# Rescheduling of the Y22 correction and of the transposed write-out in the turned part of the down projection

A Trainium2 kernel in Tile, reviewed for correctness before it was run.

## The reference

~~~python
import jax, jax.numpy as jnp
from jax import lax
import numpy as np
D_MODEL = 2048
BATCH = 1
SEQ = 512
DEPTH = 1
HEAD_DIM = 64
A_HEADS = 8
A_WIDTH = A_HEADS * HEAD_DIM
DILATED_PAIRS = ((128, 1), (512, 4), (2048, 16))
B_WIDTH = 512
CONV_WIDTH = 31
C_Q_HEADS = 16
C_KV_HEADS = 2
C_WIDTH = C_Q_HEADS * HEAD_DIM
C_WINDOW = 128
MIX_WIDTH = A_WIDTH + B_WIDTH + C_WIDTH
IN_WIDTHS = (A_WIDTH, A_WIDTH, A_WIDTH,
             B_WIDTH, B_WIDTH,
             C_WIDTH, C_KV_HEADS * HEAD_DIM, C_KV_HEADS * HEAD_DIM)
IN_WIDTH = sum(IN_WIDTHS)
D_FF = -(-(8 * D_MODEL) // (3 * 256)) * 256
BLOCK = 128
EPS = 1e-6
kernel_name = "hybrid_dilated_conformer_swa_sink_block"
def _rms_norm(x, g):
    xf = x.astype(jnp.float32)
    y = xf * lax.rsqrt(jnp.mean(xf * xf, axis=-1, keepdims=True) + EPS)
    return (y * g.astype(jnp.float32)).astype(x.dtype)
def _layer_norm(x, g, b):
    xf = x.astype(jnp.float32)
    mu = jnp.mean(xf, axis=-1, keepdims=True)
    var = jnp.mean(jnp.square(xf - mu), axis=-1, keepdims=True)
    y = (xf - mu) * lax.rsqrt(var + EPS)
    return (y * g.astype(jnp.float32) + b.astype(jnp.float32)).astype(x.dtype)
def _band_attention(q, k, v, max_dist, sinks=None):
    N, L, Hq, hd = q.shape
    Hk = k.shape[2]
    G = Hq // Hk
    blk = min(BLOCK, L)
    nb = -(-L // blk)
    Lp = nb * blk
    C = blk + max_dist
    qb = jnp.pad(q, ((0, 0), (0, Lp - L), (0, 0), (0, 0))).reshape(N, nb, blk, Hk, G, hd)
    kp = jnp.pad(k, ((0, 0), (max_dist, Lp - L), (0, 0), (0, 0)))
    vp = jnp.pad(v, ((0, 0), (max_dist, Lp - L), (0, 0), (0, 0)))
    idx = jnp.arange(nb)[:, None] * blk + jnp.arange(C)[None, :]
    kb = kp[:, idx]
    vb = vp[:, idx]
    s = jnp.einsum('nbqhgd,nbkhd->nbhgqk', qb, kb,
                   preferred_element_type=jnp.float32) * (hd ** -0.5)
    qpos = jnp.arange(nb)[:, None] * blk + jnp.arange(blk)[None, :]
    kpos = idx - max_dist
    dist = qpos[:, :, None] - kpos[:, None, :]
    valid = (dist >= 0) & (dist <= max_dist) & (kpos[:, None, :] >= 0)
    s = jnp.where(valid[None, :, None, None], s, -jnp.inf)
    m = jnp.max(s, axis=-1)
    if sinks is not None:
        sk = sinks.astype(jnp.float32).reshape(Hk, G)[None, None, :, :, None]
        m = jnp.maximum(m, sk)
    p = jnp.exp(s - m[..., None])
    denom = jnp.sum(p, axis=-1)
    if sinks is not None:
        denom = denom + jnp.exp(sk - m)
    o = jnp.einsum('nbhgqk,nbkhd->nbqhgd', p, vb.astype(jnp.float32))
    denom_t = jnp.transpose(denom, (0, 1, 4, 2, 3))
    o = o / denom_t[..., None]
    lse = jnp.transpose(m, (0, 1, 4, 2, 3)) + jnp.log(denom_t)
    o = o.reshape(N, Lp, Hq, hd)[:, :L]
    lse = lse.reshape(N, Lp, Hq)[:, :L]
    return o, lse
def _dilated_mixture(q, k, v):
    B, S, H, hd = q.shape
    outs, lses = [], []
    for (w, d) in DILATED_PAIRS:
        def to_res(t):
            return t.reshape(B, S // d, d, H, hd).transpose(0, 2, 1, 3, 4).reshape(B * d, S // d, H, hd)
        o, lse = _band_attention(to_res(q), to_res(k), to_res(v), w // d)
        outs.append(o.reshape(B, d, S // d, H, hd).transpose(0, 2, 1, 3, 4).reshape(B, S, H, hd))
        lses.append(lse.reshape(B, d, S // d, H).transpose(0, 2, 1, 3).reshape(B, S, H))
    wts = jax.nn.softmax(jnp.stack(lses, axis=0), axis=0)
    return jnp.einsum('cbsh,cbshd->bshd', wts, jnp.stack(outs, axis=0))
def _conformer_conv(u, gate, conv_w, conv_b, ln_g, ln_b):
    h = u * jax.nn.sigmoid(gate)
    C = h.shape[-1]
    y = lax.conv_general_dilated(h, conv_w[:, None, :].astype(h.dtype), window_strides=(1,),
                                 padding=[(CONV_WIDTH - 1, 0)],
                                 dimension_numbers=('NWC', 'WIO', 'NWC'),
                                 feature_group_count=C)
    y = y + conv_b
    return jax.nn.silu(_layer_norm(y, ln_g, ln_b))
def setup_inputs(seed: int = 0) -> dict:
    key = jax.random.key(seed)
    ks = jax.random.split(key, 17)
    f32 = jnp.float32
    nrm = lambda k, shp: jax.random.normal(k, shp, dtype=f32)
    return {
        "x": nrm(ks[0], (BATCH, SEQ, D_MODEL)),
        "norm1_g": 1.0 + 0.02 * nrm(ks[1], (DEPTH, D_MODEL)),
        "w_in": nrm(ks[2], (DEPTH, D_MODEL, IN_WIDTH)) * D_MODEL ** -0.5,
        "a_q_g": 1.0 + 0.02 * nrm(ks[3], (DEPTH, HEAD_DIM)),
        "a_k_g": 1.0 + 0.02 * nrm(ks[4], (DEPTH, HEAD_DIM)),
        "conv_w": nrm(ks[5], (DEPTH, CONV_WIDTH, B_WIDTH)) * CONV_WIDTH ** -0.5,
        "conv_b": 0.02 * nrm(ks[6], (DEPTH, B_WIDTH)),
        "conv_ln_g": 1.0 + 0.02 * nrm(ks[7], (DEPTH, B_WIDTH)),
        "conv_ln_b": 0.02 * nrm(ks[8], (DEPTH, B_WIDTH)),
        "c_q_g": 1.0 + 0.02 * nrm(ks[9], (DEPTH, HEAD_DIM)),
        "c_k_g": 1.0 + 0.02 * nrm(ks[10], (DEPTH, HEAD_DIM)),
        "c_sinks": 0.5 * nrm(ks[11], (DEPTH, C_Q_HEADS)),
        "w_out": nrm(ks[12], (DEPTH, MIX_WIDTH, D_MODEL)) * MIX_WIDTH ** -0.5,
        "norm2_g": 1.0 + 0.02 * nrm(ks[13], (DEPTH, D_MODEL)),
        "w_gate": nrm(ks[14], (DEPTH, D_MODEL, D_FF)) * D_MODEL ** -0.5,
        "w_up": nrm(ks[15], (DEPTH, D_MODEL, D_FF)) * D_MODEL ** -0.5,
        "w_down": nrm(ks[16], (DEPTH, D_FF, D_MODEL)) * D_FF ** -0.5,
    }
def reference(x, norm1_g, w_in, a_q_g, a_k_g, conv_w, conv_b, conv_ln_g, conv_ln_b,
              c_q_g, c_k_g, c_sinks, w_out, norm2_g, w_gate, w_up, w_down):
    B, S, _ = x.shape
    splits = [int(s) for s in np.cumsum(IN_WIDTHS)[:-1]]
    for l in range(DEPTH):
        h = _rms_norm(x, norm1_g[l])
        proj = h @ w_in[l]
        aq, ak, av, bu, bg, cq, ck, cv = jnp.split(proj, splits, axis=-1)
        aq = _rms_norm(aq.reshape(B, S, A_HEADS, HEAD_DIM), a_q_g[l])
        ak = _rms_norm(ak.reshape(B, S, A_HEADS, HEAD_DIM), a_k_g[l])
        av = av.reshape(B, S, A_HEADS, HEAD_DIM)
        out_a = _dilated_mixture(aq, ak, av).reshape(B, S, A_WIDTH)
        out_b = _conformer_conv(bu, bg, conv_w[l], conv_b[l], conv_ln_g[l], conv_ln_b[l])
        cq = _rms_norm(cq.reshape(B, S, C_Q_HEADS, HEAD_DIM), c_q_g[l])
        ck = _rms_norm(ck.reshape(B, S, C_KV_HEADS, HEAD_DIM), c_k_g[l])
        cv = cv.reshape(B, S, C_KV_HEADS, HEAD_DIM)
        out_c, _ = _band_attention(cq, ck, cv, C_WINDOW - 1, sinks=c_sinks[l])
        out_c = out_c.reshape(B, S, C_WIDTH)
        mix = jnp.concatenate([out_a.astype(x.dtype), out_b.astype(x.dtype),
                               out_c.astype(x.dtype)], axis=-1)
        x = x + mix @ w_out[l]
        h2 = _rms_norm(x, norm2_g[l])
        x = x + (jax.nn.silu(h2 @ w_gate[l]) * (h2 @ w_up[l])) @ w_down[l]
    return x
_drawn_inputs = setup_inputs
def setup_inputs(seed=0):
    import zlib
    import numpy as np
    out = dict(_drawn_inputs(seed))
    spreads = {}
    factors = {'norm1_g': 6.191,
     'a_q_g': 8.0,
     'a_k_g': 8.0,
     'conv_b': 17.287,
     'conv_ln_g': 35.366,
     'conv_ln_b': 36.42,
     'c_q_g': 8.0,
     'c_k_g': 8.0,
     'c_sinks': 200.0,
     'norm2_g': 12.438}
    for name, (base, spread) in spreads.items():
        noise = np.random.default_rng([zlib.crc32(name.encode()), seed]).standard_normal(out[name].shape)
        drawn = base * np.exp(spread * noise) if base else spread * noise
        out[name] = __import__('jax').numpy.asarray(drawn.astype(out[name].dtype))
    for name, factor in factors.items():
        out[name] = (out[name] * factor).astype(out[name].dtype)
    return out
~~~

## The kernel before

This version passed the check below.

Parts that the change does not touch are left out, as marked.

~~~python
from collections import defaultdict
from contextlib import ExitStack
import concourse.bass as bass
import concourse.tile as tile
from concourse import mybir
from concourse._compat import with_exitstack
from concourse.masks import make_identity
F32 = mybir.dt.float32
F32R = mybir.dt.float32r
I32 = mybir.dt.int32
AF = mybir.ActivationFunctionType
ALU = mybir.AluOpType
P = 128
T = 512
NT = T // P
D = 2048
KT = D // P
HD = 64
HALF = (slice(0, HD), slice(HD, 2 * HD))
EPS = 1e-6
BIG = -1.0e30
NF = 44
F_CHUNKS = [44]
N_IN = 30
HEAD4 = 4
TAPS = 31
NB = 4
OUT_ORDER = (list(range(16)), [n + o for n in range(6) for o in (0, 8)] + [6, 7, 14, 15])
TAP_TICKS = 1.72
WARM = 10
PAUSE_FROM, TAP_PAUSE = 202, 9
SQ, VD, TD, EV = 3, 4, 2, 1
C_TICKS = (1, 6, 2, 2, 2, 2, 5, 1, 3)
A_TICKS = (0, 8, 2, 1, 3, 1, 3, 1, 2)
PROJ = ("bu0 bg0 bu1 bg1 cv ck cq0 bu2 cq3 cq1 cq5 bu3 cq2 bg2 cq7 "
        "bg3 ak2 cq4 ak0 av0 cq6 aq0 ak1 av1 aq1 av2 aq2 ak3 av3 aq3").split()
ROWS = "c0 c1 c2 c4 c5 c3 c7 c6 a0 a1 b2 b1 b0 b3 a2 a3".split()
N_SLOTS = 67
N_WIDE = 4
COLUMN_BANKS = 2
SUMS_AT = {1: [(-4, -3, 0, 2)], 2: [(-5, -2, 1, 5), (-3, -1, 2, 6)]}
RAW_PLAIN = "22b sb 21 22a 11 sa 12".split()
RAW_BUFS = 7
RAW_EARLY = 5
SPLIT_BUFS = 3
X_AHEAD = 8
SPLIT_AHEAD = 2
ORDER = (5, 1, 7, 6, 2, 4, 3)
TH = T // 2
NJ = KT // 2
NP = NF // 2
GU_ORDER = [*range(1, 5), *range(6, NP), 0, 5]
STAY = (0, 5)
BY = 4
TURNED = 16
N_TURNED = 2 * TURNED // BY
N_DOWN = N_TURNED + 8
RINGS = {"22": ("22a", "x0", "22b"), "s": ("sa", "x1", "sb"), "21": ("21", "x2"), "1": ("11", "x3", "12")}
LAID = (5, 7, 6, 4, 3, 1, 2)
# ... lines 60 to 80 left out
def kernel_body(ctx: ExitStack, tc: tile.TileContext, xT, wi, wo, wgu, wd, cst_in, outT):
    nc = tc.nc
    cp = ctx.enter_context(tc.tile_pool(name="consts", bufs=1))
    wp = ctx.enter_context(tc.tile_pool(name="weights", bufs=1))
    sp = ctx.enter_context(tc.tile_pool(name="slots", bufs=N_SLOTS))
    xp = ctx.enter_context(tc.tile_pool(name="wide", bufs=1))
    ctx.enter_context(tc.manual_schedule())
    psum = {}
    def open_banks(**pools):
# ... lines 90 to 92 left out
        for name, bufs in pools.items():
            psum[name] = psum["stack"].enter_context(
                tc.tile_pool(name=f"{name}{len(pools)}", bufs=bufs, space=bass.MemoryType.PSUM))
    psum["tiles"] = ctx.enter_context(tc.tile_pool(name="tiles", bufs=COLUMN_BANKS, space=bass.MemoryType.PSUM))
    open_banks(banks=8 - COLUMN_BANKS)
    ticks = Ticks()
    def slot(name, dt=F32, cols=T):
        return sp.tile([P, cols], dt, name=name, tag="s")
    def wide(i, name, dt=F32):
        return xp.tile([P, 2 * T], dt, name=name, tag=f"x{i}")
    def bank(name, cols=T):
        return psum["banks"].tile([P, cols], F32, name=name, tag="b")
    def column(name):
        return psum["tiles"].tile([P, T], F32, name=name, tag="c")
    units = [wi[0][:, :T], wi[0][:, T:]] + [wi[u] for u in range(1, 2 * N_IN)]
    units += [wo[2 * n + half] for half in range(2) for n in OUT_ORDER[half]]
    entries, works = [], []
    sums = defaultdict(list)
    first_sum, opening = [], f"g{GU_ORDER[0]}"
    raws, held = {}, {}
    def take(buf, key, n=1024):
# ... lines 114 to 117 left out
        else:
            raws[key] = (wp.tile([P, 1024], F32, name=f"w{key}", tag=f"raw{buf}", bufs=1), n)
        return raws[key][0]
    def drop(key):
        for buf in [b for b, k in held.items() if k == key]:
            held.pop(buf)
        return raws.pop(key)
    for u, unit in enumerate(units):
        entries.append((RAW_PLAIN[u % RAW_BUFS], u, [unit]))
        works.append((u, True, nc.vector))
    def group(name, m, n, blocks):
# ... lines 129 to 132 left out
        def add(to, a, b, last=None):
            def go():
                if to == a:
                    out = raws[key[to]][0]
                else:
                    out = take("s" + "ab"[m], key[to], n)
                eng = nc.vector if name == opening and b == "11" and to == a == "s" else nc.gpsimd
                eng.tensor_add(out[:, :n], raws[key[a]][0][:, :n], raws[key[b]][0][:, :n])
                if last:
# ... lines 142 to 152 left out
    for p in GU_ORDER:
        for m in range(2):
            group(f"{'gu'[m]}{p}", m, 1024, {f"{i + 1}{k + 1}": [wgu[4 * (p + i * NP) + 2 * m + k]]
                                             for i in range(2) for k in range(2)})
    turn = defaultdict(int)
    def ring(kind):
        turn[kind] += 1
        return RINGS[kind][(turn[kind] - 1) % len(RINGS[kind])]
    def down_group(name, n, subs):
        u, many = len(works), len(subs)
# ... lines 163 to 170 left out
        def add(i, to, a, b, last=None):
            def go():
                out = raws[key[to, i]][0] if to == a else take(into[i], key[to, i], n)
                nc.gpsimd.tensor_add(out[:, :n], raws[key[a, i]][0][:, :n], raws[key[b, i]][0][:, :n])
                if last:
                    drop(key[last, i])
# ... lines 177 to 182 left out
        for k, last in (("s", False), ("11", False), ("21", True), ("s", False), ("12", True), ("22", True), ("s", True)):
            works.extend((key[k, i], last, None) for i in range(many))
    def down_block(n, half, first, count, tiles=1):
        return [bass.AP(tensor=wd.tensor, offset=wd.offset + (n * P * NF + half * NP + first) * P,
                        ap=[[NF * P, P], *([[P * NF * P, tiles]] if tiles > 1 else ()), [1, count * P]])]
    for t in range(N_DOWN):
# ... lines 189 to 197 left out
    def pump(limit):
        while at["entry"] < len(entries) and len(raws) < limit and entries[at["entry"]][0] not in held:
            buf, key, parts = entries[at["entry"]]
            (part,) = parts
            n = part.shape[-1] * (part.shape[1] if len(part.shape) == 3 else 1)
            t = take(buf, key, n)[:, :n]
            nc.sync.dma_start(t if len(part.shape) == 2 else t.rearrange("p (n c) -> p n c", n=part.shape[1]), part)
            at["entry"] += 1
    def split_up_to(i):
        while at["split"] <= min(i, len(works) - 1):
# ... lines 208 to 210 left out
            hi = wp.tile([P, 1024], F32R, name=f"wh{u}", tag="hi", bufs=SPLIT_BUFS)
            lo = wp.tile([P, 1024], F32R, name=f"wl{u}", tag="lo", bufs=SPLIT_BUFS)
# ... lines 213 to 216 left out
            else:
                near = psum["high"].tile([P, 1024], F32R, name=f"wn{u}", tag="h")
# ... lines 219 to 237 left out
    cst = cp.tile([P, C_ALL], F32, name="cst")
# ... lines 239 to 249 left out
    nhalf = cp.tile([P, 8], F32, name="nhalf")
    nc.vector.memset(nhalf, -0.5)
    early = cp.tile([P, 1], F32, name="early")
    nc.scalar.activation(early, nhalf[:, :1], AF.Square)
    ident = cp.tile([P, P], F32, name="ident")
    make_identity(nc, ident)
    ones = cp.tile([P, 1], F32, name="ones")
    nc.vector.memset(ones, 1.0)
    bones = cp.tile([P, 2], F32, name="bones")
# ... lines 259 to 271 left out
    def small(name, cols=NT):
        return cp.tile([P, cols], F32, name=name, tag="small", bufs=24)
# ... lines 274 to 276 left out
    gqk = cp.tile([P, 2], F32, name="gqk")
    nsink = cp.tile([P, 16], F32, name="nsink")
    di = slot("di", I32)
    nc.gpsimd.iota(di, pattern=[[-1, T]], base=3 * P, channel_multiplier=1)
    di2 = slot("di2", I32)
    nc.gpsimd.iota(di2[:, :2 * P], pattern=[[-1, 2 * P]], base=P, channel_multiplier=1)
    def masks():
        df, m4, r = slot("df"), slot("m4", I32), slot("r")
# ... lines 285 to 308 left out
    def scaled(x, g, tag, k):
# ... lines 310 to 316 left out
        return hi, lo
    def add_square(acc, x, k, tag, eng=nc.gpsimd):
        if k == 0:
            nc.scalar.activation(acc, x, AF.Square)
# ... lines 321 to 324 left out
    def token_scale(acc, n, name, b=None):
# ... lines 326 to 328 left out
        nc.vector.tensor_scalar(v, b, 1.0 / n, EPS, op0=ALU.mult, op1=ALU.add)
        nc.gpsimd.tensor_tensor(r, v, nhalf[:, :NT], op=ALU.pow)
        return v, r
    g4 = [(column if j < COLUMN_BANKS - 1 else bank)(f"in{j}") for j in range(HEAD4)]
# ... lines 333 to 355 left out
    c64 = cp.tile([P, NT], F32, name="c64")
# ... lines 357 to 360 left out
    def project(name):
        b = column(name)
        for half in range(2):
            wh, wl = next_unit()
            for kk in range(8):
                k = 8 * half + kk
                s = slice(kk * P, (kk + 1) * P)
                mm3(b, wh[:, s], wl[:, s], h_hi[k], h_lo[k], k == 0, k == KT - 1)
# ... lines 369 to 378 left out
    def glu(j, bg):
        t = slot(f"bg{j}")
        nc.vector.tensor_mul(t, bg, r1b)
        nc.scalar.activation(t, t, AF.Sigmoid)
        nc.gpsimd.tensor_mul(hconv[j], hconv[j], t)
    def tap(j, i):
        w = TAPS - 1 - i
# ... lines 386 to 416 left out
    def ln_out(mix):
# ... lines 418 to 420 left out
        for j in range(NB):
            nc.scalar.activation(yconv[j], yconv[j], AF.Silu, bias=col(C_LB + j), scale=col(C_LG + j))
            mix[f"b{j}"] = yconv[j]
        for n, name in enumerate(r for r in ROWS if r[0] == "b"):
            ticks.after(1 + n, split_mix, name)
    def head_scales(b, name, then):
# ... lines 427 to 437 left out
        def total(sq):
            v = cp.tile([P, NT, 2], F32, name=name + "v", tag="hsv", bufs=3)
# ... lines 440 to 443 left out
        def power(v):
            r = cp.tile([P, NT, 2], F32, name=name + "r", tag="hsr", bufs=4)
            nc.gpsimd.tensor_tensor(r, v, nhalf.rearrange("p (a b) -> p a b", b=2), op=ALU.pow)
            then(r)
        ticks.after(SQ, flip)
# ... lines 449 to 466 left out
    def do_k(box, b, name, gi):
# ... lines 468 to 497 left out
        def low():
            for h, (hi, lo) in enumerate(box["k"]):
                nc.vector.tensor_sub(lo, both[h], hi.bitcast(F32))
    def do_v(box, b, name):
# ... lines 502 to 513 left out
        def low(src):
            for h, v in enumerate(box["v"]):
                nc.vector.tensor_sub(v[:, :, 1 - h], src[:, :, h], v[:, :, h].bitcast(F32))
        box["v at"] = ticks.now + VD + 3
        ticks.after(VD, flip)
    UNITS = {
# ... lines 520 to 522 left out
    TBANKS = {
# ... lines 524 to 527 left out
    def attention(kind, box, mix, mi, heads):
# ... lines 529 to 534 left out
        def head(h):
            es = {}
            d = cp.tile([P, 4, NT], F32, name=f"{name}d{h}", tag="soft", bufs=6)
# ... lines 538 to 567 left out
            def norm(u):
# ... lines 569 to 577 left out
                for i, k0, n, o in us[u]:
                    nc.gpsimd.tensor_scalar(e[:, o:o + n], e[:, o:o + n], rd[:, i:i + 1], None, op0=ALU.mult)
            ph, pl = {}, {}
            def block(i, j):
                for u, un in enumerate(us):
                    for ii, k0, n, o in un:
                        if ii == i:
# ... lines 585 to 601 left out
            def weigh():
                b = bank(f"{name}o{h}")
                vals = box["v"][h]
                first = True
                for t, tb in enumerate(TBANKS[kind]):
                    o = 0
                    for j, i0, i1 in tb:
# ... lines 609 to 658 left out
    taps = [(j, i) for j in range(NB) for i in range(TAPS)]
    for n, (j, i) in enumerate(taps):
        at_tap = 3 + int(n * TAP_TICKS)
        ticks.after(at_tap + TAP_PAUSE * (at_tap >= PAUSE_FROM), tap, j, i)
# ... lines 663 to 671 left out
    for name in PROJ[HEAD4:]:
        kind, what, j = name[0], name[1], name[2:]
        if name == PROJ[-1]:
            for n, row in enumerate(ROWS[:2]):
                ticks.after(4 + n, split_mix, row)
        b = project(name)
# ... lines 678 to 717 left out
    h2, tops = {}, {}
    def residual(n, b, half):
        if half == 0:
            t = x2[n] = xr.pop(n)
            nc.vector.tensor_add(t, t, b)
# ... lines 723 to 741 left out
    def add_x2(n, sq):
        j = n % NJ
        eng = nc.gpsimd if n < KT - 2 else nc.vector
        if n < NJ:
            tops[j] = slot(f"ta{j}")
# ... lines 747 to 776 left out
    def first_two(*ns):
        two = [((bank if i else column)(f"o0_{n}"), *next_unit(SPLIT_AHEAD - i)) for i, n in enumerate(ns)]
        for k in range(8):
            row = ROWS[k]
# ... lines 781 to 786 left out
            ticks.tick()
        for i, n in enumerate(ns):
            residual(n, two[i][0], 0)
            load_x(i + 2)
    load_x(0)
    load_x(1)
    late.append(True)
    for half in range(2):
        for i, n in enumerate(OUT_ORDER[half]):
            if half == 0 and i < 2:
                if i == 0:
                    first_two(*OUT_ORDER[0][:2])
                continue
            if half == 1 and i == 2:
                ticks.drain()
                b = None
                open_banks(banks=4 - COLUMN_BANKS, high=2)
            b = column(f"o{half}_{n}")
            wh, wl = next_unit()
            if half == 1 and i == KT - 1:
                drop(first_sum[0][1])
            for kk in range(8):
                if half == 1 and i == KT - 2 and kk == 4:
                    first_sum[0][0]()
                k = 8 * half + kk
                row = ROWS[k]
                while row not in m_hi and row not in mix:
                    ticks.tick()
                split_rows(k)
                s = slice(kk * P, (kk + 1) * P)
                mm3(b, wh[:, s], wl[:, s], m_hi[row], m_lo[row], kk == 0, kk == 7)
                if kk % 4 == 3 or i == 0 or (half == 1 and n == KT - 1 and kk % 2):
                    ticks.tick()
            residual(n, b, half)
            if half == 0:
                load_x(i + 2)
                if i >= 8 and ROWS[i] in mix:
                    split_mix(ROWS[i])
        for row in ROWS[8 * half:8 * half + 8]:
            if half == 0:
                m_hi.pop(row), m_lo.pop(row)
    m_hi = m_lo = r1b = mult_a = bias_a = bias_c = None
    r2b = cp.tile([P, 3 * TH], F32, name="r2b")
    R_12, R_21, R_1, R_2 = r2b[:, :T], r2b[:, TH:], r2b[:, :TH], r2b[:, TH:T]
    n2 = {}
    outs = [(bank if i < 4 - COLUMN_BANKS else column)(f"out{i}") for i in range(4)]
    def norm2a():
        n2["b"] = psum["high"].tile([P, 1024], F32, name="n2s", tag="h")
        n2["r"] = token_scale(ssum2, D, "n2", n2["b"][:, :NT])[1]
    def norm2b():
        b = spread(n2["r"], "r2s", n2.pop("b")[:, T:])
        nc.scalar.copy(R_12, b)
        nc.scalar.copy(r2b[:, T:], b[:, :TH])
    acts = {}
    od = {p: tc.dram_tile([P, 7 * T], F32, name=f"od{p}") for p in range(NP)}
    evacs, extras = [], []
    flip = [1]
    def run(queue):
        for fn, *args in queue.pop(0) if queue else ():
            fn(*args)
    def later(n, fn, *args, queue=evacs):
        while len(queue) <= n:
            queue.append([])
        queue[n].append((fn, *args))
    class Block:
        def __init__(self, name, m):
            self.name = name
            self.banks = dict(zip((5, 1, 7, 6), outs if m == 0 else (outs[3], outs[1], outs[2], outs[0])))
            self.banks.update({3: self.banks[5], 4: self.banks[7], 2: self.banks[1]})
        def multiply(self, q, w, xs, first=0, last=True):
            wh, wl = w
            b = self.banks[q]
            at = [(x, slice(j * P, (j + 1) * P)) for j, x in enumerate(xs, first)]
            begin = first == 0 and q in (5, 1, 6, 7)
            for low in ((0, 1) if flip[0] else (1, 0)):
                for x, s in at:
                    out, lhs, rhs = (b[:, TH:], wl, x[:, :TH]) if low else (b, wh, x)
                    nc.tensor.matmul(out, lhs[:, s], rhs, start=begin, stop=last and low == flip[0] and x is xs[-1],
                                     skip_group_check=True)
                    begin = False
            flip[0] = 1 - flip[0]
            if last:
                later(0, self.done, q)
        def both(self, q, out):
            nc.vector.tensor_reduce(out, self.banks[q].rearrange("p (a b) -> p b a", a=2),
                                    axis=mybir.AxisListType.X, op=ALU.add)
        def add(self, q, out, first=None, sign=nc.vector.tensor_add):
            main, rest = halves(self.banks[q])
            sign(out, out if first is None else first, main)
            sign(out, out, rest)
    class Wide(Block):
        def __init__(self, p, m, gate):
            super().__init__(f"{'gu'[m]}{p}", m)
            self.p, self.gate = p, gate
        def done(self, q):
            if q == 1:
                self.u = slot(f"{self.name}u")
                self.u1, self.u2 = halves(self.u)
                self.both(1, self.u1)
            elif q == 7:
                self.l, self.r = slot(f"{self.name}l"), slot(f"{self.name}r")
                self.both(7, self.r[:, :TH])
                self.add(5, self.r[:, :TH], sign=nc.vector.tensor_sub)
            elif q == 6:
                self.add(6, self.u2, self.u1)
                nc.gpsimd.tensor_sub(self.r[:, :TH], self.r[:, :TH], self.u2)
            elif q == 2:
                self.both(2, self.r[:, TH:])
                self.finish(self.r, self.gate and self.gate.r)
            elif q == 4:
                c21 = self.l[:, TH:]
                main, rest = halves(self.banks[4])
                nc.vector.tensor_sub(c21, main, self.u2)
                nc.vector.tensor_add(c21, c21, rest)
            elif q == 3:
                self.add(3, self.l[:, :TH], self.u2)
                self.u = self.u1 = self.u2 = None
                self.finish(self.l, self.gate and self.gate.l)
                if self.gate:
                    for n, piece in ((0, self.sums1), (1, self.piece3), (3, self.piece1), (4, self.sums2),
                                     (6, self.piece2), (8, self.piece4)):
                        later(n, piece, queue=extras)
        def finish(self, t, gate):
            nc.gpsimd.tensor_mul(t, t, gate if gate is not None else R_21)
            if gate is None:
                later(0, nc.scalar.activation, t, t, AF.Silu, queue=extras)
                later(1, nc.gpsimd.tensor_mul, t, t, R_21, queue=extras)
        def sums1(self):
            self.gate = None
            self.ta, self.tb = slot(f"{self.name}ta"), slot(f"{self.name}tb")
            (c12, c21), (c22, c11), (n1, n3) = halves(self.l), halves(self.r), halves(self.ta)
            nc.gpsimd.tensor_sub(n1, c11, c12)
            nc.gpsimd.tensor_sub(n3, c12, c22)
        def sums2(self):
            (c12, c21), (c22, c11) = halves(self.l), halves(self.r)
            (n1, n3), (n2, n4) = halves(self.ta), halves(self.tb)
            nc.gpsimd.tensor_sub(n2, n3, c11)
            nc.gpsimd.tensor_add(n4, n2, c21)
        def piece(self, at, src):
            n = src.shape[-1] // TH
            near = psum["high"].tile([P, 1024], F32R, name=f"{self.name}n{at}", tag="h")[:, :n * TH]
            nc.scalar.copy(near, src)
            def tokens(ap, inner):
                return ap.rearrange(f"p ({inner}) -> p a b c", b=2, c=32) if self.p < TURNED else ap
            for k in range(n):
                q, s = LAID[at + k], slice(k * TH, (k + 1) * TH)
                t = slot(f"a{q}_{self.p}", F32R)
                nc.scalar.copy(tokens(t[:, :TH], "b a c"), tokens(src[:, s], "a b c"))
                nc.vector.tensor_sub(tokens(t[:, TH:], "b a c"), tokens(src[:, s], "a b c"),
                                     tokens(near[:, s].bitcast(F32), "a b c"))
                if self.p in STAY:
                    acts[q, self.p] = t
                else:
                    later(0, nc.sync.dma_start, od[self.p][:, (at + k) * T:(at + k + 1) * T], t.bitcast(F32),
                          queue=extras)
        def piece1(self):
            self.piece(0, self.ta)
        def piece2(self):
            self.piece(2, self.tb)
            self.ta = self.tb = None
        def piece3(self):
            self.piece(4, self.r)
        def piece4(self):
            self.piece(6, self.l[:, TH:])
            self.l = self.r = None
    y, sums_y = {}, {}
    yd = {n: tc.dram_tile([2, P, T], F32, name=f"yd{n}") for n in range(0, KT, 2)}
    def load_y(t):
        if N_TURNED <= t < N_DOWN:
            for n in (t - N_TURNED, t - N_TURNED + 8):
                y[n], x2[n] = slot(f"y{n}"), slot(f"x2_{n}")
                d = yd[n - n % 2]
                nc.sync.dma_start(y[n].rearrange("p (k a x) -> p k a x", k=2, a=4),
                                  bass.AP(tensor=d.tensor, offset=d.offset + n % 2 * P * 64,
                                          ap=[[64, P], [P * T, 2], [32 * T, 4], [1, 64]]))
                nc.sync.dma_start(x2[n], x2d[n])
    class Turned:
        def __init__(self, t):
            self.t, self.first, self.last = t, t < 2, t >= N_TURNED - 2
            self.at = 7 * t
            if self.first:
                sums_y[t % 2] = {}
            self.y = sums_y[t % 2]
            self.u = None
        def banks(self, i):
            k = (self.at + i) % 2
            return outs[2 * k:2 * k + 2]
        def multiply(self, i, sub, w, xs):
            wh, wl = (v.rearrange("p (n j d) -> p j n d", n=4, j=2) for v in w)
            to = [b.rearrange("p (n d) -> p n d", n=4) for b in self.banks(i)]
            lows, highs = slice(TH, T), slice(0, TH)
            todo = [(h, j, x[:, part], wh) for j, x in enumerate(xs) for part in (highs, lows) for h in range(2)]
            todo += [(h, j, x[:, highs], wl) for h in range(2) for j, x in enumerate(xs)]
            started = set()
            for n, (h, j, x, v) in enumerate(todo):
                nc.tensor.matmul(to[h], x[:, h * P:(h + 1) * P], v[:, j], start=sub == 0 and h not in started,
                                 stop=sub == 1 and n in (len(todo) - 1, len(todo) - 1 - len(xs)))
                started.add(h)
            if sub == 1:
                later(0, self.done, ORDER[i], self.banks(i))
        def pair(self, name):
            return [slot(f"{name}{h}") for h in range(2)]
        def done(self, q, banks):
            y, name = self.y, f"Y{self.t}"
            y11, y12, y21, y22 = (y.get(k) for k in ("11", "12", "21", "22"))
            for h, b in enumerate(banks):
                if q == 5:
                    if self.first:
                        for k in ("12", "22"):
                            y.setdefault(k, []).append(slot(f"{name}_{k}{h}"))
                        nc.scalar.copy(y["12"][h], b)
                        nc.scalar.mul(y["22"][h], b, -1.0)
                    else:
                        nc.vector.tensor_add(y12[h], y12[h], b)
                        nc.vector.tensor_sub(y22[h], y22[h], b)
                elif q == 1:
                    if self.first:
                        y.setdefault("11", []).append(slot(f"{name}_11{h}"))
                        nc.scalar.copy(y["11"][h], b)
                    else:
                        self.u = (self.u or []) + [slot(f"{name}u{h}")]
                        nc.scalar.copy(self.u[h], b)
                        nc.vector.tensor_add(y11[h], y11[h], b)
                elif q == 7:
                    if self.first:
                        y.setdefault("21", []).append(slot(f"{name}_21{h}"))
                        nc.scalar.copy(y["21"][h], b)
                    else:
                        nc.vector.tensor_add(y21[h], y21[h], b)
                    nc.vector.tensor_add(y22[h], y22[h], b)
                elif q == 6:
                    if self.first:
                        self.u = (self.u or []) + [slot(f"{name}u{h}")]
                        nc.vector.tensor_add(self.u[h], y11[h], b)
                    else:
                        nc.vector.tensor_add(self.u[h], self.u[h], b)
                else:
                    t = {2: y11, 4: y21, 3: y12}[q][h]
                    nc.vector.tensor_add(t, t, b)
            if q == 6:
                for t, op in ((y21, nc.gpsimd.tensor_sub), (y12, nc.gpsimd.tensor_add), (y22, nc.gpsimd.tensor_sub)):
                    for h in range(2):
                        op(t[h], t[h], self.u[h])
                self.u = None
            if self.last:
                for n, part in enumerate({2: (("11", 0), ("11", 1)), 4: (("21", 0), ("21", 1)),
                                          3: (("12", 0), ("12", 1), ("22", 0), ("22", 1))}.get(q, ())):
                    later(n // 2 if self.t % 2 == 0 else 1 + n, self.turn, *part, queue=extras)
        def turn(self, at, half):
            z = slot(f"z{self.t}_{at}{half}")
            to = z.rearrange("p (b h c) -> p b h c", b=8, h=2)
            for h in range(2):
                nc.vector.transpose(to[:, :, h], self.y[at][h][:, half * TH:(half + 1) * TH].rearrange("p (c b) -> p b c", b=8))
            n = 8 * (at[0] == "2") + 4 * (self.t % 2) + 2 * half
            later(0, nc.sync.dma_start, yd[n][int(at[1]) - 1], z, queue=extras)
            if half == 1:
                self.y.pop(at)
    class Down(Block):
        def __init__(self, t):
            super().__init__(f"d{t}", t % 2)
            self.n = t - N_TURNED
            self.tail = t == N_DOWN - 1
            pair = (self.n, self.n + 8)
            self.y1, self.y2 = [y.pop(n) for n in pair]
            for n, into in zip(pair, (self.y1, self.y2)):
                later(1, nc.gpsimd.tensor_add, into, into, x2.pop(n), queue=extras)
        def store(self, n, t, cols):
            def go():
                nc.sync.dma_start(outT[n][:, cols], t[:, cols])
            if self.tail:
                go()
            else:
                later(0, go, queue=extras)
        def done(self, q):
            one, two = slice(0, TH), slice(TH, T)
            if q == 1:
                self.u = slot(f"{self.name}u")
                self.u1, self.u2 = halves(self.u)
                self.both(1, self.u1)
            elif q == 7:
                self.add(7, self.y2[:, two])
                self.add(5, self.y2[:, two], sign=nc.vector.tensor_sub)
            elif q == 6:
                self.add(6, self.u2, self.u1)
                order = [(nc.gpsimd.tensor_sub, self.y2, two), (nc.gpsimd.tensor_sub, self.y2, one),
                         (nc.gpsimd.tensor_add, self.y1, two)]
                if self.tail:
                    order[:2] = order[1::-1]
                for op, t, cols in order:
                    op(t[:, cols], t[:, cols], self.u2)
                self.u = self.u1 = self.u2 = None
                self.store(self.n + 8, self.y2, two)
            elif q != 5:
                t, n, cols = {2: (self.y1, self.n, one), 4: (self.y2, self.n + 8, one), 3: (self.y1, self.n, two)}[q]
                self.add(q, t[:, cols])
                self.store(n, t, cols)
    def load_act(q, pairs):
        for j in pairs:
            if j in STAY:
                continue
            acts[q, j] = slot(f"a{q}_{j}", F32R)
            at = LAID.index(q)
            nc.sync.dma_start(acts[q, j].bitcast(F32), od[j][:, at * T:(at + 1) * T])
    blk = gate = None
    rest = [(q, j) for q in ORDER for j in range(TURNED, NP)]
    for buf in ("x1", "x3"):
        held[buf] = "ops"
    for g in range(2 * NP + N_DOWN):
        t = g - 2 * NP
        turned = 0 <= t < N_TURNED
        if t < 0:
            p, m = GU_ORDER[g // 2], g % 2
            blk = Wide(p, m, gate if m else None)
            gate = blk if m == 0 else None
        else:
            blk = (Turned if turned else Down)(t)
        for i, q in enumerate(ORDER):
            sums_now()
            run(evacs)
            for sub in range(BY // 2 if turned else 1):
                w = next_unit(SPLIT_AHEAD - (g == 0 and i == 2))
                if g == 0 and ticks.due:
                    for first in (0, NJ // 2):
                        blk.multiply(q, w, [ops[q, j] for j in range(first, first + NJ // 2)], first, first > 0)
                        ticks.tick()
                elif t < 0:
                    blk.multiply(q, w, [ops[q, j] for j in range(NJ)])
                elif turned:
                    first = BY * (t // 2) + 2 * sub
                    blk.multiply(i, sub, w, [acts[q, j] for j in range(first, first + 2)])
                else:
                    blk.multiply(q, w, [acts[q, j] for j in range(TURNED, NP)])
            if g == 0 and i in (2, 3):
                (norm2a, norm2b)[i - 2]()
            if t == -2 and i in (3, 6):
                load_act(ORDER[i // 6], range(BY))
            if t == -1:
                for j in range(NJ):
                    ops.pop((q, j))
                if i == 1:
                    held.pop("x1"), held.pop("x3")
                    opening_ops.clear()
                if i < len(ORDER) - 2:
                    later(1 if i < len(ORDER) - 3 else 3, load_act, ORDER[i + 2], range(BY), queue=extras)
            elif turned and t % 2:
                first = BY * (t // 2)
                for j in range(first, first + BY):
                    acts.pop((q, j))
                first += BY
                if first < TURNED:
                    later(1, load_act, q, range(first, first + BY), queue=extras)
            if N_TURNED - 2 <= t < N_TURNED:
                n = 2 if t % 2 == 0 else 4
                for q2, j in rest[:n]:
                    later(1 if t % 2 else 0, load_act, q2, [j], queue=extras)
                del rest[:n]
            if i == 3:
                load_y(t + 1)
            run(extras)
    while evacs or extras:
        run(evacs)
        run(extras)
    ticks.drain()
def _layout(i):
    import numpy as np
    f = {k: np.asarray(v) for k, v in i.items()}
    x = f["x"][0]
    xT = np.ascontiguousarray(x.T).reshape(KT, P, T)
    w = f["w_in"][0].reshape(KT, P, -1)
    at = {"a": {"q": 0, "k": 512, "v": 1024}, "b": {"u": 1536, "g": 2048}, "c": {"k": 3584, "v": 3712}}
    tiles = []
    for name in PROJ:
        kind, what, j = name[0], name[1], int(name[2:] or 0)
        if kind + what == "cq":
            o = 2560 + HD * j
            tiles.append([*range(o, o + HD), *range(o + 8 * HD, o + 9 * HD)])
        else:
            o = at[kind][what] + P * j
            tiles.append(range(o, o + P))
    cols = np.concatenate([np.asarray(list(t)) for t in tiles])
    w = w[:, :, cols].reshape(KT, P, N_IN, P)
    head = w[:, :, :HEAD4].reshape(8, 2, P, HEAD4, P).transpose(0, 2, 1, 3, 4).reshape(8, P, 1024)
    rest = w[:, :, HEAD4:].reshape(2, 8, P, N_IN - HEAD4, P).transpose(3, 0, 2, 1, 4).reshape(-1, P, 1024)
    wi = np.concatenate([head, rest])
    rows = []
    for name in ROWS:
        kind, j = name[0], int(name[1:])
        if kind == "c":
            o = 1024 + HD * j
            rows += [*range(o, o + HD), *range(o + 8 * HD, o + 9 * HD)]
        else:
            o = (512 if kind == "b" else 0) + P * j
            rows += range(o, o + P)
    wo = f["w_out"][0][np.asarray(rows)].reshape(2, 8, P, KT, P)
    wo = np.ascontiguousarray(wo.transpose(3, 0, 2, 1, 4)).reshape(2 * KT, P, 1024)
    gu = [f[n][0].reshape(2, 8, P, NF, P).transpose(3, 0, 2, 1, 4) for n in ("w_gate", "w_up")]
    wgu = np.ascontiguousarray(np.stack(gu, axis=1)).reshape(4 * NF, P, 1024)
    wd, at = [], 0
    for n in F_CHUNKS:
        part = f["w_down"][0][at * P:(at + n) * P].reshape(n, P, KT, P)
        wd.append(part.transpose(2, 1, 0, 3).reshape(-1))
        at += n
    wd = np.concatenate(wd).reshape(NF * P, D)
    def per_channel(v, n):
        return v.reshape(n, P).T
    def per_dim(v):
        return np.tile(v, 2)[:, None]
    cst = np.concatenate([
# ... lines 1195 to 1202 left out
def kernel(**inputs):
# ... lines 1204 to 1208 left out
    args = [nc.dram_tensor(n, a.shape, mybir.dt.from_np(a.dtype), kind="ExternalInput").ap()
            for n, a in arrays.items()]
    out = nc.dram_tensor("out_T", (KT, P, T), F32, kind="ExternalOutput").ap()
# ... lines 1212 to 1217 left out
~~~

## The change

The change spreads GpSimd and VectorE work more evenly over the turned blocks of the down projection. The subtraction of `u` from the `22` sums leaves the burst after product 6 and runs two products later, since nothing needs that sum at once. In the last two blocks, a running counter `turns` places the eight transposes of each block. The even block issues most of them at once and holds back the two `22` halves, and the odd block issues them two or three steps apart.

~~~diff
--- before.py
+++ after.py
@@ -966,9 +966,9 @@
             self.at = 7 * t
             if self.first:
                 sums_y[t % 2] = {}
             self.y = sums_y[t % 2]
-            self.u = None
+            self.u, self.turns = None, 0
         def banks(self, i):
             k = (self.at + i) % 2
             return outs[2 * k:2 * k + 2]
         def multiply(self, i, sub, w, xs):
@@ -1023,16 +1023,20 @@
                 else:
                     t = {2: y11, 4: y21, 3: y12}[q][h]
                     nc.vector.tensor_add(t, t, b)
             if q == 6:
-                for t, op in ((y21, nc.gpsimd.tensor_sub), (y12, nc.gpsimd.tensor_add), (y22, nc.gpsimd.tensor_sub)):
+                for t, op in ((y21, nc.gpsimd.tensor_sub), (y12, nc.gpsimd.tensor_add)):
                     for h in range(2):
                         op(t[h], t[h], self.u[h])
+                for h in range(2):
+                    later(2, nc.gpsimd.tensor_sub, y22[h], y22[h], self.u[h], queue=extras)
                 self.u = None
             if self.last:
-                for n, part in enumerate({2: (("11", 0), ("11", 1)), 4: (("21", 0), ("21", 1)),
-                                          3: (("12", 0), ("12", 1), ("22", 0), ("22", 1))}.get(q, ())):
-                    later(n // 2 if self.t % 2 == 0 else 1 + n, self.turn, *part, queue=extras)
+                for part in {2: ("11",), 4: ("21",), 3: ("12", "22")}.get(q, ()):
+                    for half in range(2):
+                        n = 2 * self.turns if self.t % 2 else (0, 0, 0, 0, 0, 0, 2, 3)[self.turns]
+                        later(n, self.turn, part, half, queue=extras)
+                        self.turns += 1
         def turn(self, at, half):
             z = slot(f"z{self.t}_{at}{half}")
             to = z.rearrange("p (b h c) -> p b h c", b=8, h=2)
             for h in range(2):
~~~

## The check

The check is the build for the chip, then a run in the instruction-level simulator with its race detector on. The run must end, and the outputs must be finite and agree with the reference within bounds. The ways it can end:

A. it passes
B. a data race: two accesses to the same memory (SBUF, PSUM or DRAM) that nothing orders, a PSUM bank conflict among them
C. a semaphore race: a wait that different increments can meet, or an increment or clear that is not ordered with a wait and can change what the wait sees
D. deadlock or hang: instructions wait on each other for ever, whether the build finds the cycle, the simulator stops, or the run times out
E. NaN or inf turns up in an output or on the way
F. wrong values: finite, but they differ from the reference by more than the check allows
G. a read of memory that was never written or still holds another tile's data, or an access out of bounds
H. the build refuses the kernel: no space, an operand or instruction that the hardware rules do not allow, or a check of the builder such as low-precision accumulation
I. the chip stops the program with an error

## The review, before the run

**Time base.** Each step of the main loop runs `run(evacs)`, then the multiply, then `load_y(t + 1)` if `i == 3`, then `run(extras)`. `run` pops the head of the queue before it calls the entries. A `later(0, ..., queue=extras)` made in `done` therefore runs at the end of the same step. The same call made from inside an extra runs one step later. `done(q)` runs one step after its multiply. `N_TURNED` is 2·16//4 = 8, so the blocks with `last` are t=6 and t=7.

**Deferred `y22 -= u`.** `done(6)` runs at step 4, so the entry at offset 2 runs at the end of step 6 of the same block.
- In between, `done(2)` and `done(4)` touch only `y11` and `y21`, and `done(3)` afterwards touches only `y12`.
- The next write of this `y22` is `done(5)` of block t+2. The order of arithmetic on `y22` is unchanged.
- The queue entry keeps the `u` tiles alive after `self.u = None`. All operands are fp32 in SBUF, so the rule of the Trainium skill's PSUM page that GpSimd has no PSUM access is kept.

**PSUM.** Bank pairs still alternate by `(self.at + i) % 2`, and every read of them stays in `done`. This is safe.

**Counter.** The order is 11, 11, 21, 21, 12, 12, 22, 22, which gives indices 0 to 7 into an eight-entry tuple. `y.pop(at)` still follows half 1. This is safe.

**Slots (67).**
- At the end of t=6 there are 28 + 14 activations, 8 sums of the other parity, 6 sums still to turn, 2 `u` and up to 4 `z`, about 62.
- At t=7 step 3 there are 42 activations, 8 + 2 sums, 2 `u`, 4 tiles from `load_y` and about 2 `z`, about 60.
- The Down blocks, with the odd sums held longer, stay below that. No slot deadlock is visible.

**DRAM tiles `yd`, odd block t=7.** The last turn is at offset 14 from t=8 step 0, which is t=10 step 0, and its store is one step later. `yd[4]` and `yd[12]` are first read at t=11 step 3, and `yd[6]` and `yd[14]` at t=13 step 3. This is safe.

**DRAM tiles `yd`, even block t=6.** This is the place that deserves the least trust.
- `done(3)` of t=6 runs at t=7 step 0. `turn("22", 0)` now has offset 2, so it runs in the extras at the end of step 2.
- `turn` does not store at once. It queues `later(0, nc.sync.dma_start, yd[n][int(at[1]) - 1], z, queue=extras)`, which runs at the end of step 3. Here n = 8·1 + 4·0 + 2·0 = 8, so the store fills `yd[8][1]`.
- At t=7 step 3, `load_y(8)` is called before `run(extras)`. It loads `y[0]` and `y[8]`. For n=8 it reads `yd[8]` with `[P * T, 2]`, which covers both halves.
- The load is therefore issued before the store of `yd[8][1]`. The old offset was `n // 2` = 1, which put the turn at step 1 and the store at step 2, just in time.

Tile derives dependencies from code order, so it sees a write after a read and makes the store wait for the load. That closes the race suspicion and gives no cycle, but the load takes bytes that nothing has written. `yd[8]` itself has its storage, and `yd[8][0]` was stored at t=7 step 0. The bytes belong to the right tile, so this is not another tile's data.

Never-written memory holds NaN in the simulator. Columns 256 to 511 of `y[8]` become NaN. `Down(8)` adds `x2` to them, corrects them with products 7, 5, 1 and 6, and stores them to `outT[8]`.

The other early reads are in time: `yd[0]` is complete by step 1, and `yd[8][0]` by step 0. `turn("22", 1)` fills `yd[10]`, which is first read at t=9 step 3.

The defect is an unwritten read. The likely report is the NaN it carries, though a tool may name the read itself.

Chances: A 4%, B 4%, C 1%, D 3%, E 49%, F 6%, G 31%, H 1%, I 1%.

Forecast: E.

## The result

The version produced NaN or inf.

~~~text
NonfiniteError: yd8_5952 has 32768 nan elements, 50%
~~~

## The repair

A later version passed the same check. Against the failing version:

~~~diff
--- before.py
+++ after.py
@@ -1027,19 +1027,19 @@
                 for t, op in ((y21, nc.gpsimd.tensor_sub), (y12, nc.gpsimd.tensor_add)):
                     for h in range(2):
                         op(t[h], t[h], self.u[h])
                 for h in range(2):
                     later(2, nc.gpsimd.tensor_sub, y22[h], y22[h], self.u[h], queue=extras)
                 self.u = None
             if self.last:
                 for part in {2: ("11",), 4: ("21",), 3: ("12", "22")}.get(q, ()):
                     for half in range(2):
-                        n = 2 * self.turns if self.t % 2 else (0, 0, 0, 0, 0, 0, 2, 3)[self.turns]
+                        n = 2 * self.turns if self.t % 2 else (0, 0, 0, 0, 0, 1, 1, 2)[self.turns]
                         later(n, self.turn, part, half, queue=extras)
                         self.turns += 1
         def turn(self, at, half):
             z = slot(f"z{self.t}_{at}{half}")
             to = z.rearrange("p (b h c) -> p b h c", b=8, h=2)
             for h in range(2):
                 nc.vector.transpose(to[:, :, h], self.y[at][h][:, half * TH:(half + 1) * TH].rearrange("p (c b) -> p b c", b=8))
             n = 8 * (at[0] == "2") + 4 * (self.t % 2) + 2 * half
             later(0, nc.sync.dma_start, yd[n][int(at[1]) - 1], z, queue=extras)
@@ -1138,19 +1138,19 @@
                     acts.pop((q, j))
                 first += BY
                 if first < TURNED:
                     later(1, load_act, q, range(first, first + BY), queue=extras)
             if N_TURNED - 2 <= t < N_TURNED:
                 n = 2 if t % 2 == 0 else 4
                 for q2, j in rest[:n]:
                     later(1 if t % 2 else 0, load_act, q2, [j], queue=extras)
                 del rest[:n]
-            if i == 3:
+            if i == (5 if turned else 3):
                 load_y(t + 1)
             run(extras)
     while evacs or extras:
         run(evacs)
         run(extras)
     ticks.drain()
 def _layout(i):
     import numpy as np
     f = {k: np.asarray(v) for k, v in i.items()}
~~~

## Which parts matter

Each of these was run through the same check:

- only the part of the repair at lines 1036 to 1036 (from `n = 2 * self.turns if self.t % 2 else (0, 0, 0, 0, 0, 0, 2, 3)[self.tu`) of the failing version: passed the check
- only the part of the repair at lines 1147 to 1147 (from `if i == 3:`) of the failing version: passed the check

## Why

**The fault.** The DRAM tile `yd[8]` is loaded before one of its two halves has been stored. Two lines meet. The new offsets are `n = 2 * self.turns if self.t % 2 else (0, 0, 0, 0, 0, 0, 2, 3)[self.turns]`, and the unchanged load sits under `if i == 3:`, ahead of `run(extras)`.

**Order of events.** The last product of block t=6 is 3, so `done(3)` runs in `run(evacs)` at t=7 step 0.
- `turn("22", 0)` has counter 6 and hence offset 2. It runs in the extras at the end of step 2.
- `turn` queues its store with `later(0, ...)`. The current queue level has already been popped, so the store of `yd[8][1]` is issued at the end of step 3.
- At step 3, `load_y(8)` is called before those extras. For n=8 its pattern, with `[P * T, 2]`, reads both halves of `yd[8]`.

Dependencies follow code order. The load comes first, so it has no store of `yd[8][1]` to wait for. The later store can only be made to wait for the load. Nothing deadlocks, and the load takes DRAM that nothing has written, which the simulator fills with NaN.

**The numbers in the message.** The load of `y[8]` covers 2 · 4 · 128 · 64 = 65536 elements, and half of them, 32768, come from `yd[8][1]`. That is the `32768 nan elements, 50%` reported. Half of the whole tile would be 65536, since `yd[8]` holds 2 · 128 · 512 = 131072 elements. The count therefore fits the bytes that this load reads.

In the version before the change, the offset for this part was `n // 2` = 1. The turn ran at step 1 and the store at step 2, one step ahead of the load.

**The repair.** Each of its two parts passed the check alone, so either one cures the fault by itself.
- The tuple `(0, 0, 0, 0, 0, 1, 1, 2)` gives `turn("22", 0)` offset 1 again. The store is issued at step 2 and the load at step 3.
- `if i == (5 if turned else 3):` moves the load to step 5, after the store at step 3. `load_y` acts only when its argument is at least `N_TURNED` = 8, so t=7 is the only turned block where this line changes anything.

Both put the store before the load in code order, where Tile can order the two. They restore the data and do not merely silence the check. Together they leave three steps between store and load.

Inside the tuple, only the entry for counter 6 bears on this fault. The entries for counters 5 and 7 concern `yd[2]` and `yd[10]`, first read at t=9 step 3, long after either version stores them. Changing the counter 6 entry alone was not run.

The deferred `nc.gpsimd.tensor_sub` on `y22`, the counter `turns` and the odd block's offsets `2 * self.turns` stay as they are in the repaired version and in both partial repairs, all of which passed, so they do not cause this failure by themselves.

**Not settled.** The suffix `5952` is not tied to an instruction here. The message does not say outright that the DMA load raised it; the name and the count point there.

## On a chip

By the code, yes: the load would be issued before the store, so columns 256 to 511 of `y[8]` would take whatever HBM held there, and the `Down` block would add that into `outT[8]`. The result would be wrong unless that memory happened to hold the right values, it would not necessarily be NaN, and nothing in the code would report it; no chip run is shown.

## The review in hindsight

The review found the fault and chose the right letter. The deciding step was following the work one level past the turn: "`turn` does not store at once", which put the store of `yd[8][1]` at the end of step 3, set against "`load_y(8)` is called before `run(extras)`". Checking that the old offset stored at step 2, "just in time", showed that the change had used up the only margin.

It followed the NaN through `Down(8)` to `outT[8]`, which agrees with the code, but did not work out where a checker would meet it first. The tool named the DRAM tile itself. Counting the load's 65536 elements, half of them unwritten, would have predicted the figure. The 31% left on G reflects that open point about how the tool would report the read.

## What to carry to other kernels

When deferred work is moved later in a software queue, follow it to its last effect: the effect of a delayed step that queues a further step can land a trip later than the step's own offset says. Then compare that trip with the earliest reader, including whether the reader is called before or after the queue runs within the same trip. Automatic dependency tracking orders accesses as the code issues them, so a load issued ahead of its store is not made to wait for it. A later store and an earlier load can each be the cause, and in this kernel moving either one was a cure, as the two separate runs show.
